# A change to a kernel

A Trainium2 kernel in raw Bass. Each change is traced through the code before it is run; then its result is given, and at the end why.

## The inputs

From the reference program:

~~~python
D_MODEL = 1024
BATCH = 1
SEQ = 256
DEPTH = 1
DEC_BATCH = 1
DEC_SEQ = 512
PAST_LEN = 128
RET_HEADS = 8
RET_DK = 64
RET_DV = 64
RET_WIDTH = RET_HEADS * RET_DV
RET_CHUNK = 128
ROPE_BASE = 10000.0
HG_HEADS = 4
HG_DK = 128
HG_DV = 128
HG_KDIM = HG_HEADS * HG_DK
HG_WIDTH = HG_HEADS * HG_DV
HG_CHUNK = 64
HG_SUB = 8
D_FF = 2816
CONV_W = 3
EPS = 1e-6
IN_SPLITS = (RET_HEADS * RET_DK, RET_HEADS * RET_DK, RET_WIDTH, RET_WIDTH,
             HG_KDIM, HG_KDIM, HG_KDIM, HG_WIDTH, HG_WIDTH, D_MODEL, D_MODEL)
D_IN = 2 * RET_HEADS * RET_DK + 2 * RET_WIDTH + 3 * HG_KDIM + 2 * HG_WIDTH + 2 * D_MODEL
F32 = jnp.float32
kernel_name = "hybrid_retention_hgrn2_convffn_encoder"
_drawn_inputs = setup_inputs
def setup_inputs(seed: int = 0) -> dict:
    key = jax.random.key(seed)
    ks = jax.random.split(key, 16)
    def dense(k, shape, fan_in):
        return jax.random.normal(k, shape, F32) * fan_in ** -0.5
    def gain(k, shape):
        return 1.0 + 0.02 * jax.random.normal(k, shape, F32)
    return {
        "x_prompt": jax.random.normal(ks[0], (BATCH, SEQ, D_MODEL), F32),
        "x_sample": jax.random.normal(ks[1], (DEC_BATCH, DEC_SEQ, D_MODEL), F32),
        "w_in": dense(ks[2], (DEPTH, D_MODEL, D_IN), D_MODEL),
        "lower_bounds": 0.1 * jax.random.normal(ks[3], (DEPTH + 1, 2, HG_KDIM), F32),
        "w_ret_norm": gain(ks[4], (DEPTH, RET_WIDTH)),
        "w_hg_norm": gain(ks[5], (DEPTH, HG_WIDTH)),
        "w_ret_up": dense(ks[6], (DEPTH, RET_WIDTH, D_MODEL), RET_WIDTH),
        "w_hg_up": dense(ks[7], (DEPTH, HG_WIDTH, D_MODEL), HG_WIDTH),
        "w_out": dense(ks[8], (DEPTH, D_MODEL, D_MODEL), D_MODEL),
        "norm_mix": gain(ks[9], (DEPTH, D_MODEL)),
        "norm_ffn": gain(ks[10], (DEPTH, D_MODEL)),
        "w_ffn_in": dense(ks[11], (DEPTH, D_MODEL, 2 * D_FF), D_MODEL),
        "conv_w": dense(ks[12], (DEPTH, CONV_W, D_FF), CONV_W),
        "conv_b": 0.01 * jax.random.normal(ks[13], (DEPTH, D_FF), F32),
        "w_ffn_down": dense(ks[14], (DEPTH, D_FF, D_MODEL), D_FF),
        "norm_final": gain(ks[15], (D_MODEL,)),
    }
def setup_inputs(seed=0):
    import zlib
    import numpy as np
    out = dict(_drawn_inputs(seed))
    spreads = {}
    factors = {'lower_bounds': 8.0,
     'w_ret_norm': 28.754,
     'w_hg_norm': 27.09,
     'norm_mix': 3.305,
     'norm_ffn': 14.338,
     'conv_b': 39.736,
     'norm_final': 8.191}
    for name, (base, spread) in spreads.items():
        noise = np.random.default_rng([zlib.crc32(name.encode()), seed]).standard_normal(out[name].shape)
        drawn = base * np.exp(spread * noise) if base else spread * noise
        out[name] = jnp.asarray(drawn.astype(out[name].dtype))
    for name, factor in factors.items():
        out[name] = (out[name] * factor).astype(out[name].dtype)
    return out
~~~

## The kernel

This version passes the check below. Parts that the changes do not touch are left out, as marked.

~~~python
from contextlib import ExitStack
import numpy as np
import concourse.bass as bass
from concourse import mybir
ALU = mybir.AluOpType
ACT = mybir.ActivationFunctionType
F32 = mybir.dt.float32
F32R = mybir.dt.float32r
U32 = mybir.dt.uint32
P = 128
D = 1024
KD = D // P
NS, NP = 512, 256
T = NS + NP
NT = T // P
# ... lines 16 to 20 left out
NF = FF // P
# ... lines 22 to 103 left out
V_MIX, V_FFN, V_GATE, V_CONV, V_LB = 0, 8, 16, 24, 24 + 4 * NF
# ... lines 105 to 125 left out
def build(nc, x_s, x_p, units, pairs, vec, w_final, ident_d, masks_d, rot_d, strips_d, y_s, y_p):
    with ExitStack() as ctx:
# ... lines 128 to 138 left out
        hn, x_in, xn, y32, junk = region(
            ("hn", [P, 2, KD, T], F32R),
            ("x_in", [P, NT, D], F32), ("xn0", [P, 2, D], F32), ("y32_0", [P, 2, D], F32), ("junk0", [P, D], F32))
# ... lines 142 to 174 left out
        x_ld = [sem(f"x_loaded{t}") for t in range(NT)]
# ... lines 176 to 291 left out
        def _(sp):
# ... lines 293 to 298 left out
            for t in range(NT):
                sp.dma_start(x_in[:, t, :], xs[t] if t < 4 else xp[t - 4]).then_inc(x_ld[t], 16)
            def mixer_loads(hd):
                for u in range(U_MIX):
                    load(hd * U_MIX + u, u % 2)
                    if u == 5:
                        after(sp, rp, 12 * hd)
                        src = strips_d[hd] if isinstance(hd, int) else strips_d[at(hd), :, :].rearrange("a p n -> (a p) n")
                        sp.dma_start(strips[:].rearrange("p a n -> p (a n)"), src).then_inc(strip_ld, 16)
            mixer_loads(0)
            with sp.Fori(1, HEADS_H) as hd:
                mixer_loads(hd)
            with sp.Fori(U_HG // 2, (U_O0 + 4) // 2) as i:
                load(2 * i, 0)
                load(2 * i + 1, 1)
            sp.wait_ge(unit_done, U_O0)
            sp.dma_start(h[:, 0:4, :], x_s.rearrange("(t p) d -> p t d", p=P)).then_inc(h_ld, 16)
            sp.dma_start(h[:, 4:6, :], x_p.rearrange("(t p) d -> p t d", p=P)).then_inc(h_ld, 16)
            with sp.Fori((U_O0 + 4) // 2, U_D // 2) as i:
                load(2 * i, 0)
                load(2 * i + 1, 1)
            for j in SEQ[:-2] + [SEQ[-1], SEQ[-2]]:
                b, prior = raw_of(j), prior_of(j)
                if j == 0:
                    sp.wait_ge(lo_split, U_D)
                elif j == 1:
                    sp.wait_ge(w_done, 2 * NT)
                elif prior is None:
                    sp.wait_ge(fdone, ORD[NF - 1, A11] + 1)
                else:
                    sp.wait_ge(flo, max(ORD[prior, A12], ORD[prior, S1]) + 1)
                sp.dma_start(raws[b][:, 0, :], pairs[j, 0]).then_inc(pu_ld[b], 16)
                if prior is not None:
                    sp.wait_ge(flo, ORD[prior, S3] + 1)
                sp.dma_start(raws[b][:, 1, 0:PIECE], pairs[j, 1][:, 0:PIECE]).then_inc(pw_ld[b], 16)
                if j == 1:
                    sp.dma_start(seconds[b], pairs[j, 0][:, 0:PIECE]).then_inc(b11_ld, 16)
                    sp.dma_start(fourth, pairs[j, 0][:, PIECE:UNIT]).then_inc(b21_ld, 16)
                if prior is not None:
                    sp.wait_ge(flo, ORD[prior, S4] + 1)
                sp.dma_start(raws[b][:, 1, PIECE:UNIT], pairs[j, 1][:, PIECE:UNIT]).then_inc(pv_ld[b], 16)
            sp.wait_ge(fdone, ORD[NF - 1, S4] + 1)
            sp.dma_start(wfin[:], w_final).then_inc(fin_ld, 16)
            ys = y_s.rearrange("(t p) d -> t p d", p=P)
            yp = y_p.rearrange("(t p) d -> t p d", p=P)
            for t in range(NT):
                sp.wait_ge(out_rdy0, t + 1)
                sp.wait_ge(out_rdy, t + 1)
                sp.dma_start(ys[t] if t < 4 else yp[t - 4], hw[:, t, :]).then_inc(out_st, 16)
            sp.wait_ge(out_st, 16 * NT)
        @blk.scalar
        def _(act):
            act.dma_start(vecs[:], vec).then_inc(vec_ld, 16)
            act.dma_start(ident[:], ident_d).then_inc(vec_ld, 16)
            def split_hi(n, slot):
                after(act, raw_ld[slot % 2], 8 * (n - slot % 2) + 16)
                after(act, unit_done, n - 3)
                act.activation(ring[:, 2 * slot:2 * slot + 2, 0, :], pieces(raw[:, slot % 2, :]), ACT.Copy).then_inc(hi_split, 1)
            def square(src, t, base, out):
                act.drain()
                act.activation(out, src, ACT.Square, accum_out=stat[:, 0, t:t + 1]).then_inc(sq_done, 1)
            def sqrt(t, base):
                act.wait_ge(var_done, base + t + 1)
                act.activation(stat[:, 2, t:t + 1], stat[:, 1, t:t + 1], ACT.Sqrt).then_inc(sd_done, 1)
            def norm_hi(t, base, y):
                act.wait_ge(y_done, base + t + 1)
                act.activation(hn[:, 0, :, t * P:(t + 1) * P], y[:, t % 2, :].rearrange("p (k n) -> p k n", k=KD),
# ... lines 366 to 381 stand in the diff
            act.dma_start(masks[:], masks_d).then_inc(mix_ld, 16)
            act.wait_ge(lb_max, 1)
            act.activation(lbt[:, 0:2, :], lb[:], ACT.Exp).then_inc(lb_exp, 1)
            def dense(u):
                return ps[:, 2 * (u % 2):2 * (u % 2) + 2, :].rearrange("p b n -> p (b n)")[:, 0:T]
            def pair(j):
                return ps[:, 4 + 2 * (j % 2):6 + 2 * (j % 2), :].rearrange("p b n -> p (b n)")
            def sigmoid(n, i, u):
                act.wait_ge(unit_done, n + 1)
                after(act, sc, i - 2)
                ins = act.activation(sig[:, u % 2, :], dense(u), ACT.Sigmoid)
                ins.then_inc(sg, 1)
                return ins
            def free_dense(u):
                act.drain().then_inc(dfree[u % 2], 1)
            def copy_y(hd, level):
                i = level.bit_length() - 1
                act.wait_ge(k_up, 9 * hd + 1 + i)
                act.wait_ge(mj, jobs_done(hd, "diag" if i == 0 else LEVELS[i - 1]))
                act.activation(strided(yc[:], 0, [[2 * level, T // (2 * level)], [level, 2], [1, level]]),
                               facing(tree_k[:], level, 0, T), ACT.Copy).then_inc(yc_done, 1)
            def swap(hd, u, i):
                act.wait_ge(unit_done, U_MIX * hd + u + 1)
                after(act, rot_done, 2 * hd + i)
                for q in range(4):
                    to = (q ^ 1) * 32
                    ins = act.activation(swp[to:to + 32, :], dense(u)[q * 32:q * 32 + 32, :], ACT.Copy)
                ins.then_inc(swap_done, 1)
            def turn_v(hd, u, job_before):
                act.wait_ge(unit_done, U_MIX * hd + u + 1)
                after(act, mj, job_before)
                act.activation(vT[:], dense(u), ACT.Copy).then_inc(vt_done, 1)
                free_dense(u)
            def move(hd, job):
                act.wait_ge(mj, jobs_done(hd, job))
                src = pair(JOBS.index(job))
                if job == "hgT":
                    act.activation(hv[:], src[:, 0:T], ACT.Copy).then_inc(mv, 1)
                elif job == "rvT":
                    act.activation(rv[:], src[:, 0:T], ACT.Copy).then_inc(mv, 1)
                elif job == "hgPV":
                    act.activation(otok[:, 0, :], src[:, 0:T], ACT.Copy).then_inc(mv, 1)
                elif job == "hoT":
                    tile = hd + HEADS_H - 1
                    dst, src, w = (oT[:, tile, :], src[:, 0:T], vecs[:, V_GATE + tile:V_GATE + tile + 1]) if isinstance(hd, int) else (
                        oT[:, at(tile), :], src[:, None, 0:T], vecs[:, bass.ds(V_GATE + tile, 1)])
                    act.activation(dst, src, ACT.Copy, scale=w).then_inc(mv, 1)
                elif job == 128:
                    for off, m in ((P, 0), (NS, 1)):
                        act.activation(strided(pt[:], off, [[2 * NS + 2 * P, 2], [1, P]]),
                                       strided(src, m * P, [[2 * P, 2], [1, P]]), ACT.Copy)
                    act.activation(pt[:, 4 * NS + P:4 * NS + 3 * P], src[:, NS:NS + 2 * P], ACT.Copy).then_inc(mv, 1)
                else:
                    act.activation(strided(pt[:], 2 * P, [[NS, 2], [1, 2 * P]]),
                                   strided(src, 0, [[2 * P, 2], [1, 2 * P]]), ACT.Copy)
                    act.activation(strided(pt[:], 2 * NS, [[NS, 2], [1, 2 * P]]),
                                   strided(src, 4 * P, [[2 * P, 2], [1, 2 * P]]), ACT.Copy).then_inc(mv, 1)
            def ret_hi(hd):
                act.wait_ge(rot_done, 2 * hd + 2)
                after(act, rpv, 12 * hd)
                for a in range(2):
                    own = slice(64 * a, 64 * a + 64)
                    for to in (0, 64):
                        act.activation(kdup[to:to + 64, a, :], kT[own, :], ACT.Copy)
                    ins = act.activation(qsplit[own, a, :], qT[own, :], ACT.Copy)
# ... lines 447 to 455 left out
            def mixer(hd, first):
# ... lines 457 to 459 left out
                split_hi(n + 2, 2)
                sigmoid(n, 4 * hd + 1, 0)
                free_dense(0)
                split_hi(n + 3, 3)
                sigmoid(n + 1, 4 * hd + 2, 1)
                free_dense(1)
                split_hi(n + 4, 0)
# ... lines 467 to 470 left out
                split_hi(n + 5, 1)
# ... lines 472 to 476 left out
                split_hi(n + 6, 2)
# ... lines 478 to 481 left out
                split_hi(n + 7, 3)
# ... lines 483 to 486 left out
                split_hi(n + 8, 0)
# ... lines 488 to 491 left out
                split_hi(n + 9, 1)
# ... lines 493 to 498 left out
            split_hi(U_HG + 2, 2)
            sigmoid(U_HG, 17, 0)
            split_hi(U_HG + 3, 3)
            sigmoid(U_HG + 1, 18, 1)
            split_hi(U_HG + 4, 0)
# ... lines 504 to 506 left out
            split_hi(U_HG + 5, 1)
# ... lines 508 to 516 left out
            with act.Fori(0, 2) as i2:
                for jj in range(4):
                    n = U_UP + 12 * i2 + 3 * jj
                    j = 4 * i2 + jj
                    split_hi(n + 2, (3 * jj + 2) % 4)
                    sigmoid(n, 20 + 2 * j + 1, 0)
                    free_dense(0)
                    split_hi(n + 3, (3 * jj + 3) % 4)
                    sigmoid(n + 1, 20 + 2 * j + 2, 1)
                    free_dense(1)
                    split_hi(n + 4, (3 * jj + 4) % 4)
                    act.wait_ge(m32, j + 1)
                    act.activation(merged[:, 0, at(j), :], tg[:, None, 0, :], ACT.Copy).then_inc(mhi, 1)
            for n in range(U_O0, U_O1):
                split_hi(n + 2, (n + 2) % 4)
            split_hi(U_O1 + 2, 2)
            split_hi(U_O1 + 3, 3)
# ... lines 534 to 589 left out
            def centre(i):
# ... lines 591 to 599 left out
                act.activation(cb[:, HALF:T], bank, ACT.Identity, bias=b, scale=w)
                act.activation(cb[:, 0:HALF], u2[:, i % 2, 0:HALF], ACT.Identity, bias=b, scale=w).then_inc(c_done, 1)
# ... lines 602 to 667 left out
                if hi == NF:
                    hi_upto(PLACE[down_pair(qs[-1]), A11] + 6)
                    gelu(hi - 1)
                    gate_hi(NF - 1)
                for n, x in enumerate(DOWN[d]):
                    hi_upto(PLACE[down_pair(qs[-1]), x] + 6)
                    if n == 1 and hi < NF:
                        gelu(hi - 1)
                    if n == 2 and hi < NF:
                        gate_hi(hi - 1)
                    if hi == NF and n == 2:
                        act.wait_ge(fdone, ORD[NF - 1, S4] + 1)
                        for t in range(3):
                            act.wait_ge(h_up, down_base(d) + 3 + t + 1)
                            squares(t, early(t), stat[:, 4, t:t + 1]).then_inc(half_sq, 1)
            base, order = down_base(len(STAGES) - 1), DOWN[-1]
            for t in range(3):
                act.wait_ge(h_up, base + 3 * order.index(S4) + t + 1)
                squares(t, late(t), stat[:, 0, t:t + 1]).then_inc(sq_done, 1)
            act.wait_ge(var_done, 2 * NT + 1)
            act.activation(stat[:, 2, 0:3], stat[:, 1, 0:3], ACT.Sqrt).then_inc(sd_done, 1)
            act.wait_ge(root_done, 1)
            act.wait_ge(weighed, 3)
            for t in range(3):
                act.activation(hw[:, t, early(t)], hw[:, t, early(t)], ACT.Copy, scale=stat[:, 3, t:t + 1]).then_inc(out_rdy0, 1)
            for t in range(3, NT):
                act.wait_ge(h_up, base + 3 * order.index(S3) + t - 3 + 1)
                squares(t, early(t), stat[:, 4, t:t + 1]).then_inc(half_sq, 1)
            for t in range(3, NT):
                act.wait_ge(h_up, base + 18 + t - 3 + 1)
                squares(t, late(t), stat[:, 0, t:t + 1]).then_inc(sq_done, 1)
                act.wait_ge(var_done, 2 * NT + 1 + t - 3 + 1)
                act.activation(stat[:, 2, t:t + 1], stat[:, 1, t:t + 1], ACT.Sqrt).then_inc(sd_done, 1)
                act.wait_ge(root_done, 1 + t - 3 + 1)
                act.wait_ge(weighed, 6 + t - 3 + 1)
                act.activation(hw[:, t, early(t)], hw[:, t, early(t)], ACT.Copy, scale=stat[:, 3, t:t + 1]).then_inc(out_rdy0, 1)
        @blk.vector
        def _(dve):
            def split_lo(n, slot):
                after(dve, hi_split, n + 1)
                dve.tensor_tensor(ring[:, 2 * slot:2 * slot + 2, 1, :], pieces(raw[:, slot % 2, :]),
                                  ring[:, 2 * slot:2 * slot + 2, 0, :].bitcast(F32), ALU.subtract).then_inc(lo_split, 1)
            def variance(t, base):
                dve.wait_ge(sq_done, base + t + 1)
                dve.tensor_scalar(stat[:, 1, t:t + 1], stat[:, 0, t:t + 1], 1.0 / D, EPS, ALU.mult,
                                  ALU.add).then_inc(var_done, 1)
            def scale(src, t, base, out):
                dve.wait_ge(sd_done, base + t + 1)
                dve.reciprocal(stat[:, 3, t:t + 1], stat[:, 2, t:t + 1])
                dve.drain()
                if t >= 2:
                    dve.wait_ge(tr_done, base + t - 1)
                dve.tensor_scalar(out[:, t % 2, :], src, stat[:, 3, t:t + 1], None, ALU.mult).then_inc(xn_done, 1)
            def weigh(t, base, col, bank, y):
                dve.wait_ge(tr_done, base + t + 1)
                y = y[:, t % 2, :].rearrange("p (k n) -> p k n", k=KD)
                dve.tensor_tensor(y,
                                  ps[:, bank:bank + 2, :].rearrange("p b (k n) -> p (b k) n", n=P),
                                  vecs[:, col:col + KD, None].broadcast_to([P, KD, P]), ALU.mult).then_inc(y_done, 1)
            def norm_low(t, base, y):
                dve.wait_ge(yhi_done, base + t + 1)
                y = y[:, t % 2, :].rearrange("p (k n) -> p k n", k=KD)
                dve.tensor_tensor(hn[:, 1, :, t * P:(t + 1) * P], y,
                                  hn[:, 0, :, t * P:(t + 1) * P].bitcast(F32), ALU.subtract).then_inc(ylo_done, 1)
                dve.drain()
# ... lines 733 to 750 stand in the diff
            dve.tensor_tensor(lb[:], lrow, lbt[:, 2:3, :].broadcast_to([P, 2, 8]), ALU.subtract).then_inc(lb_max, 1)
            dve.wait_ge(lb_exp, 1)
            dve.tensor_tensor(lbt[:, 2, :], lbt[:, 0, :], lbt[:, 1, :], ALU.add)
            dve.drain()
            dve.reciprocal(lbt[:, 1, :], lbt[:, 2, :])
            dve.drain()
            dve.tensor_tensor(lb[:, 0, :], lbt[:, 0, :], lbt[:, 1, :], ALU.mult)
            dve.drain()
            dve.tensor_scalar(lb[:, 1, :], lb[:, 0, :], -1.0, 1.0, ALU.mult, ALU.add)
            dve.drain()
            def dense(u):
                return ps[:, 2 * (u % 2):2 * (u % 2) + 2, :].rearrange("p b n -> p (b n)")[:, 0:T]
            def pair(j):
                return ps[:, 4 + 2 * (j % 2):6 + 2 * (j % 2), :].rearrange("p b n -> p (b n)")
            def decay(pr, i):
                a, m = divmod(i, 6)
                dve.wait_ge(rs, 12 * pr + i + 1)
                if i >= 4:
                    dve.wait_ge(rpv, 12 * pr + i - 3)
                width = NS if m < 4 else NP
                c0 = STRIP - NS - P * (m % 4)
                dve.tensor_tensor(pt[:, (i % 4) * NS:(i % 4) * NS + width], ps[:, 4 + i % 2, 0:width],
                                  strips[:, a, c0:c0 + width], ALU.mult).then_inc(rp, 1)
            def ret_gate(i, u):
                dve.wait_ge(sg, i)
                dve.tensor_tensor(rgate[:], dense(u), sig[:, u % 2, :], ALU.mult).then_inc(sc, 1)
                dve.drain().then_inc(dfree[u % 2], 1)
            def hg_gate(hd, u):
                dve.wait_ge(sg, 17 + hd)
                dve.tensor_tensor(sig[:, u % 2, :], dense(u), sig[:, u % 2, :], ALU.mult)
                dve.drain().then_inc(dfree[u % 2], 1)
                dve.wait_ge(mv, moved_to(hd + 1, "hoT"))
                dve.tensor_tensor(oT[:, HEADS_H + hd, :], oT[:, HEADS_H + hd, :], sig[:, u % 2, :], ALU.mult).then_inc(sc, 1)
            groups = ((otok[:, 0, :].rearrange("p (c e) -> p c e", e=P), osq[:, 0, :].rearrange("p (c e) -> p c e", e=P), 0, NT, P),
                      (otok[:, 1, :].rearrange("p (c e) -> p c e", e=DK_R), osq[:, 1, :].rearrange("p (c e) -> p c e", e=DK_R), NT, 3 * NT, DK_R))
            def head_squares(pr):
                dve.wait_ge(sqh, pr + 1)
                for _, square, c0, c1, _ in groups:
                    dve.tensor_reduce(hstat[:, 2, c0:c1], square, mybir.AxisListType.X, ALU.add)
                dve.drain()
                for _, _, c0, c1, width in groups:
                    ins = dve.tensor_scalar(hstat[:, 0, c0:c1], hstat[:, 2, c0:c1], 1.0 / width, EPS, ALU.mult, ALU.add)
                ins.then_inc(veps, 1)
            def head_norm(pr):
                dve.wait_ge(sdh, pr + 1)
                dve.reciprocal(hstat[:, 2, :], hstat[:, 1, :])
                dve.drain()
                for out, _, c0, c1, width in groups:
                    dve.tensor_tensor(out, out, hstat[:, 2, c0:c1, None].broadcast_to([P, c1 - c0, width]),
                                      ALU.mult).then_inc(normed, 1)
            def ret_finish(hd):
                dve.wait_ge(mj, jobs_done(hd, "roT"))
                pr = hd - 1
                if isinstance(hd, int):
                    dve.scalar_tensor_tensor(out=oT[:, pr, :], in0=pair(1)[:, 0:T], scalar=vecs[:, V_GATE + pr:V_GATE + hd],
                                             in1=rgate[:], op0=ALU.mult, op1=ALU.mult).then_inc(mg, 1)
                else:
                    dve.scalar_tensor_tensor(out=oT[:, at(pr), :], in0=pair(1)[:, None, 0:T],
                                             scalar=vecs[:, bass.ds(V_GATE + pr, 1)], in1=rgate[:, None, :],
                                             op0=ALU.mult, op1=ALU.mult).then_inc(mg, 1)
                dve.drain()
            def forget(hd, d):
                c = 4 * d + hd
                cols = (lb[:, 1, c:c + 1], lb[:, 0, c:c + 1]) if isinstance(c, int) else (lb[:, 1, at(c)], lb[:, 0, at(c)])
                dve.wait_ge(sg, 4 * hd + 1 + d)
# ... lines 816 to 877 left out
            def mixer(hd, first):
# ... lines 879 to 881 left out
                split_lo(n + 2, 2)
# ... lines 883 to 891 left out
                split_lo(n + 3, 3)
# ... lines 893 to 896 left out
                split_lo(n + 4, 0)
# ... lines 898 to 903 left out
                split_lo(n + 5, 1)
# ... lines 905 to 910 left out
                split_lo(n + 6, 2)
# ... lines 912 to 919 left out
                split_lo(n + 7, 3)
# ... lines 921 to 926 left out
                split_lo(n + 8, 0)
                merge(hd, 64)
                update(hd, 128)
                split_lo(n + 9, 1)
# ... lines 931 to 935 left out
            split_lo(U_HG + 2, 2)
# ... lines 937 to 943 left out
            split_lo(U_HG + 3, 3)
# ... lines 945 to 947 left out
            split_lo(U_HG + 4, 0)
# ... lines 949 to 951 left out
            split_lo(U_HG + 5, 1)
# ... lines 953 to 960 left out
            with dve.Fori(0, 2) as i2:
                for jj in range(4):
                    n = U_UP + 12 * i2 + 3 * jj
                    j = 4 * i2 + jj
                    split_lo(n + 2, (3 * jj + 2) % 4)
                    split_lo(n + 3, (3 * jj + 3) % 4)
                    split_lo(n + 4, (3 * jj + 4) % 4)
# ... lines 968 to 982 left out
            for n in range(U_O0, U_O1):
                split_lo(n + 2, (n + 2) % 4)
            split_lo(U_O1 + 2, 2)
# ... lines 986 to 989 left out
            split_lo(U_O1 + 3, 3)
# ... lines 991 to 1186 left out
                        dve.scalar_tensor_tensor(out=stat[:, 1, 0:3], in0=stat[:, 0, 0:3], scalar=1.0 / D, in1=stat[:, 5, 0:3],
                                                 op0=ALU.mult, op1=ALU.add).then_inc(var_done, 1)
                        dve.wait_ge(sd_done, 2 * NT + 1)
                        dve.reciprocal(stat[:, 3, 0:3], stat[:, 2, 0:3]).then_inc(root_done, 1)
                        dve.wait_ge(root_done, 1)
                        for t in range(3):
                            dve.tensor_scalar(hw[:, t, late(t)], hw[:, t, late(t)], stat[:, 3, t:t + 1], None, ALU.mult).then_inc(out_rdy, 1)
                    elif x == S3:
                        dve.drain()
                        for t in range(3, NT):
                            dve.tensor_tensor(hw[:, t, early(t)], h[:, t, early(t)], wfin[:, early(t)], ALU.mult).then_inc(weighed, 1)
                        dve.wait_ge(half_sq, NT)
                        dve.tensor_scalar(stat[:, 5, 3:NT], stat[:, 4, 3:NT], 1.0 / D, EPS, ALU.mult, ALU.add).then_inc(half_var, 1)
            for t in range(3, NT):
                down_sums(d, hi, qs, A22, (t - 3,))
                dve.drain()
                dve.tensor_tensor(hw[:, t, late(t)], h[:, t, late(t)], wfin[:, late(t)], ALU.mult).then_inc(weighed, 1)
                dve.wait_ge(sq_done, 2 * NT + t + 1)
                dve.wait_ge(half_var, 2)
                dve.tensor_scalar(stat[:, 1, t:t + 1], stat[:, 0, t:t + 1], 1.0 / D, stat[:, 5, t:t + 1], ALU.mult,
                                  ALU.add).then_inc(var_done, 1)
                dve.wait_ge(sd_done, 2 * NT + 1 + t - 3 + 1)
                dve.reciprocal(stat[:, 3, t:t + 1], stat[:, 2, t:t + 1]).then_inc(root_done, 1)
                dve.wait_ge(root_done, 1 + t - 3 + 1)
                dve.tensor_scalar(hw[:, t, late(t)], hw[:, t, late(t)], stat[:, 3, t:t + 1], None, ALU.mult).then_inc(out_rdy, 1)
        @blk.gpsimd
        def _(pool):
            def blocks(t):
                return t.rearrange("p (a n) -> p a n", a=HK)
            r = raws[raw_of(0)]
            b11, b21, b12, b22 = (blocks(r[:, a, b * PIECE:b * PIECE + PIECE]) for a in range(2) for b in range(2))
            pool.wait_ge(mlo, KD)
            pool.wait_ge(pu_ld[raw_of(0)], 16)
            pool.wait_ge(pw_ld[raw_of(0)], 16)
            pool.wait_ge(pv_ld[raw_of(0)], 16)
            pool.tensor_tensor(FIRST[S1], b12, b11, ALU.add).then_inc(first_sum, 1)
            pool.wait_ge(first_sum, 1)
            pool.tensor_tensor(FIRST[S2], b22, FIRST[S1], ALU.add).then_inc(first_sum, 1)
            pool.tensor_tensor(b12, b22, b12, ALU.add).then_inc(first_sum, 1)
            pool.wait_ge(first_sum, 2)
            pool.tensor_tensor(FIRST[A22], b21, FIRST[S2], ALU.add).then_inc(first_sum, 1)
            pool.wait_ge(y_done, NT + 2)
            for x in SUMS:
                combine_tokens(pool, 0, x, s_done, 0)
            sum_weights(pool, 1, S3)
            sum_weights(pool, 1, S1)
            b = raw_of(1)
            pool.wait_ge(b11_ld, 16)
            pool.wait_ge(t_sum[S3][b], 16)
            pool.dma_start(seconds[b], raws[b][:, 1, 0:PIECE], accum_op=ALU.add).then_inc(second_sum, 16)
            pool.wait_ge(b21_ld, 16)
            pool.wait_ge(second_sum, 16)
            pool.dma_start(fourth, seconds[b], accum_op=ALU.add).then_inc(t_sum[A22][b], 16)
            for j, x in SUMMED:
                if j > 1:
                    sum_weights(pool, j, x)
        @blk.tensor
        def _(pe):
            def transposes(src, bank, t, base):
                pe.wait_ge(xn_done, base + t + 1)
                for k in range(KD):
                    ins = pe.transpose(ps[:, bank + k // 4, (k % 4) * P:(k % 4 + 1) * P],
                                       src[:, t % 2, k * P:(k + 1) * P], ident[:])
                ins.then_inc(tr_done, 1)
            pe.wait_ge(vec_ld, 32)
            def first_transposes(t):
# ... lines 1253 to 1259 stand in the diff
                    w = ring[:, piece, a, w0:w1]
                    x = m[:, b, mt, cols[0]:cols[1]]
                    ins = pe.matmul(out, w if stationary_w else x, x if stationary_w else w,
                                    start=start and i == 0, stop=stop and i == 2)
                return ins
            def part(n, slot, bank, i):
                if i == 0:
                    pe.wait_ge(lo_split, n + 1)
                (c0, w), ks = (GROUPS[0], range(2 * i, 2 * i + 2)) if i < 4 else (GROUPS[1], range(4 * (i - 4), 4 * (i - 4) + 4))
                for k in ks:
                    ins = passes(ps[:, bank + (i >= 4), 0:w], 2 * slot + k // HK, k % HK * P, k % HK * P + P, hn, k, (c0, c0 + w),
                                 k == 0, k == KD - 1)
                if i == 5:
                    ins.then_inc(unit_done, 1)
            def banks(j):
                return 4 + 2 * (j % 2)
            def score(pr, i):
                a, m = divmod(i, 6)
                c0, w = GROUPS[m // 4]
                if i >= 2:
                    pe.wait_ge(rp, 12 * pr + i - 1)
                pe.matmul(ps[:, 4 + i % 2, 0:w], kdup[:, a, m * P:(m + 1) * P], qsplit[:, a, c0:c0 + w],
                          start=True, stop=False)
                pe.matmul(ps[:, 4 + i % 2, 0:w], klow[:, a, m * P:(m + 1) * P], qsplit[:, a, c0:c0 + w],
                          start=False, stop=True).then_inc(rs, 1)
            def values(pr, i):
                a, m = divmod(i, 6)
                c0, w = GROUPS[m // 4]
                pe.wait_ge(rp, 12 * pr + i + 1)
                for c in range(w // P):
                    col = c * P + 64 * a
                    ins = pe.matmul(ps[:, 6 + m // 4, col:col + 64], pt[:, (i % 4) * NS + c * P:(i % 4) * NS + (c + 1) * P],
                                    rv[:, m * P + 64 * a:m * P + 64 * a + 64], start=a == 0 and m in (0, 4) and c == 0,
                                    stop=m in (3, 5), skip_group_check=True)
                ins.then_inc(rpv, 1)
            def retention_start(pr):
                pe.wait_ge(kq_lo, pr + 1)
                pe.wait_ge(mv, moved_to(pr, "rvT"))
                score(pr, 0)
                score(pr, 1)
            def retention_part(pr, i):
                values(pr, i)
                if i + 2 < 12:
                    score(pr, i + 2)
            def job(hd, what, first=False):
                j = JOBS.index(what)
                b = banks(j)
                if j == 0:
                    pe.wait_ge(rp, 12 * hd)
                elif j == 1:
                    pe.wait_ge(ro, hd)
                elif first and j < 4:
                    pe.wait_ge(y_done, NT)
                elif JOBS[j - 2] in MERGED:
                    pe.wait_ge(mg, merged_to(hd, JOBS[j - 2]))
                else:
                    pe.wait_ge(mv, moved_to(hd, JOBS[j - 2]))
                out = lambda c0, w: psf[:, b * 512 + c0:b * 512 + c0 + w]
                tok = lambda c: (c * P, (c + 1) * P)
                if what == "diag":
                    pe.wait_ge(qk_done, hd + 1)
                    for c in range(NT):
                        ins = pe.matmul(out(c * P, P), yc[:, c * P:(c + 1) * P], qh[:, c * P:(c + 1) * P], start=True, stop=True)
                elif what in ("hoT", "roT"):
                    x = ("hoT", "roT").index(what)
                    pe.wait_ge(normed, 2 * hd - 1 + x)
                    for c in range(NT):
                        ins = pe.transpose(out(c * P, P), otok[:, x, c * P:(c + 1) * P], ident[:])
                elif what in ("hgT", "rvT"):
                    pe.wait_ge(vt_done, 2 * hd + (1 if what == "hgT" else 2))
                    for c in range(NT):
                        ins = pe.transpose(out(c * P, P), vT[:, c * P:(c + 1) * P], ident[:])
                elif what == "hgPV":
                    pe.wait_ge(mg, merged_to(hd, 64))
                    pe.wait_ge(mv, moved_to(hd, 256))
                    for c in range(NT):
                        keys = range(4) if c < 4 else range(4, 6)
                        for m in keys:
                            s0 = m * NS + c * P if m < 4 else 4 * NS + (m - 4) * NP + (c - 4) * P
                            ins = pe.matmul(out(c * P, P), pt[:, s0:s0 + P], hv[:, m * P:(m + 1) * P],
                                            start=m == keys[0], stop=m == keys[-1])
                elif what < 128:
                    i = what.bit_length() - 1
                    pe.wait_ge(yc_done, 7 * hd + i + 1)
                    pe.wait_ge(q_up, 9 * hd + 1 + i)
                    for c in range(NT):
                        ins = pe.matmul(out(c * P, P), yc[:, c * P:(c + 1) * P], facing(tree_q[:], what, c * P, P),
                                        start=True, stop=True)
                else:
                    i = what.bit_length() - 1
                    pe.wait_ge(q_up, 9 * hd + 1 + i)
                    pe.wait_ge(k_up, 9 * hd + 1 + i)
                    cb_ = what // P
                    for m in range(NT if what == 128 else 4):
                        right = (m // cb_) % 2
                        q0 = (m // (2 * cb_)) * 2 * what + (0 if right else what)
                        ins = pe.matmul(out(m * what, what), tree_k[:, right, m * P:(m + 1) * P],
                                        tree_q[:, 1 - right, q0:q0 + what], start=True, stop=True)
                ins.then_inc(mj, 1)
            WHEN = {(3, 5): "diag", (4, 1): 1, (4, 3): 2, (4, 5): 4, (5, 0): "hgT", (5, 2): 8,
                    (5, 4): 16, (6, 0): 32, (6, 2): 64, (6, 5): 128, (7, 1): 256, (7, 3): "hgPV", (7, 5): "rvT"}
            def mixer_part(hd, first, u, i):
                k = 6 * u + i
                if not first and k == 1:
                    retention_start(hd - 1)
                if not first and 2 <= k < 14:
                    retention_part(hd - 1, k - 2)
                if not first and (u, i) == (3, 2):
                    job(hd, "hoT")
                    job(hd, "roT")
                if u > 3 or (u, i) == (3, 5):
                    if (u, i) in WHEN:
                        job(hd, WHEN[u, i], first)
            def first_units():
                for c in range(NT // 2):
                    for u in range(2):
                        if c == 0:
                            pe.wait_ge(lo_split, u + 1)
                        if u == 0:
                            pe.wait_ge(ylo_done, 2 * c + 2)
                        c0 = 2 * c * P
                        bank = 2 * u + c // 2
                        for k in range(KD):
                            ins = passes(ps[:, bank, c0 % NS:c0 % NS + 2 * P], 2 * u + k // HK, k % HK * P, k % HK * P + P, hn, k,
# ... lines 1384 to 1391 stand in the diff
                for u in range(2 if first else 0, U_MIX):
                    after(pe, dfree[u % 2], 4 * hd + u // 2)
                    for i in range(6):
                        part(U_MIX * hd + u, u % 4, 2 * (u % 2), i)
                        mixer_part(hd, first, u, i)
            mixer(0, True)
            with pe.Fori(1, HEADS_H) as hd:
                mixer(hd, False)
            for u in range(HEADS_H):
                pe.wait_ge(dfree[u % 2], 16 + u // 2)
                for i in range(6):
                    part(U_HG + u, u, 2 * (u % 2), i)
                    if (u, i) != (3, 5):
                        mixer_part(HEADS_H, False, u, i)
            with pe.Fori(0, 2) as i2:
                for jj in range(4):
                    n = U_UP + 12 * i2 + 3 * jj
                    j = 4 * i2 + jj
                    for u in range(2):
                        pe.wait_ge(dfree[u], 18 + j)
                        for i in range(6):
                            part(n + u, (3 * jj + u) % 4, 2 * u, i)
                    pe.wait_ge(lo_split, n + 3)
                    pe.wait_ge(glo, KD)
                    pe.wait_ge(upf, j + 1)
                    for kind in range(2):
                        for b, (c0, w) in enumerate(GROUPS):
                            for k in range(4 * kind, 4 * kind + 4):
                                ins = passes(ps[:, 4 + 2 * kind + b, 0:w], 2 * ((3 * jj + 2) % 4) + k // HK, k % HK * P,
                                             k % HK * P + P, gated, k, (c0, c0 + w), k % 4 == 0, k % 4 == 3)
                    ins.then_inc(unit_done, 1)
            def rows(n, k2, m, mt, t, bank, start, stop):
                return passes(ps[:, bank, :], 2 * n % 8 + k2, 0, PIECE, m, mt, (t * P, (t + 1) * P), start, stop, stationary_w=False)
            pe.wait_ge(dfree[0], 26)
            pe.wait_ge(dfree[1], 26)
            for k in range(KD):
                n = U_O0 + k // 2
                if k % 2 == 0:
                    pe.wait_ge(lo_split, n + 1)
                pe.wait_ge(mlo, k + 1)
                for t in range(NT):
                    if k == 0 and t == 4:
                        pe.wait_ge(upf, KD + 1)
                    ins = rows(n, k % 2, merged, k, t, t, k == 0, k == KD - 1)
                    if k == KD - 1:
                        ins.then_inc(w_done, 1)
                if k == KD - 1:
                    pe.drain().then_inc(unit_done, 1)
                elif k % 2 == 1:
                    ins.then_inc(unit_done, 1)
            def second_transposes(o):
                if o > 0:
                    pe.wait_ge(y_done, NT + o)
                transposes(hxn, 4, o, NT)
            for o, t in enumerate(TILES2):
                if o >= 2:
                    pe.wait_ge(h_up, o - 1)
                for k in range(KD):
                    n = U_O1 + k // 2
                    if o == 0 and k % 2 == 0:
                        pe.wait_ge(lo_split, n + 1)
                    ins = rows(n, k % 2, merged, k, t, (6 + o) % 8, k == 0, k == KD - 1)
                    if o == NT - 1 and k % 2 == 1 and k < KD - 1:
                        ins.then_inc(unit_done, 1)
                ins.then_inc(w_done, 1)
# ... lines 1457 to 1616 left out
~~~

## The check

Each version is built for the chip and then run in the instruction-level simulator with its race detector on. The run must end, and the outputs must be finite and agree with the reference within bounds. A version can fail by a data race, a semaphore race, a deadlock, NaN or inf, wrong values, a read of memory that it has not written, or a refusal by the build. The simulator fills memory that was never written with NaN and refuses most reads of bytes that still belong to an earlier tile.

## Change 1, to the kernel above

~~~diff
--- before.py
+++ after.py
@@ -366,16 +366,24 @@
                                ACT.Copy).then_inc(yhi_done, 1)
             act.wait_ge(seeded, 1)
             act.activation(hstat[:, 1, 0:1], hstat[:, 0, 0:1], ACT.Sqrt)
-            for t in range(-3, NT):
-                if t + 3 < NT:
-                    act.wait_ge(x_ld[t + 3], 16)
-                    square(x_in[:, t + 3, :], t + 3, 0, junk[:])
-                if 0 <= t + 2 < NT:
+            def first_square(t):
+                act.wait_ge(x_ld[t], 16)
+                square(x_in[:, t, :], t, 0, junk[:])
+            first_square(0)
+            for t in range(3):
+                first_square(t + 1)
+                sqrt(t, 0)
+            first_square(4)
+            norm_hi(0, 0, y32)
+            sqrt(3, 0)
+            split_hi(0, 0)
+            norm_hi(1, 0, y32)
+            split_hi(1, 1)
+            first_square(5)
+            for t in range(2, NT):
+                norm_hi(t, 0, y32)
+                if t < 4:
                     sqrt(t + 2, 0)
-                if t >= 0:
-                    norm_hi(t, 0, y32)
-                if t in (0, 1):
-                    split_hi(t, t)
             act.wait_ge(yhi_done, NT)
             act.wait_ge(ylo_done, NT)
             act.dma_start(rot[:], rot_d).then_inc(mix_ld, 16)
@@ -733,18 +741,34 @@
             dve.memset(hstat[:, 0, 0:1], 1.0).then_inc(seeded, 1)
             for a in range(2):
                 dve.memset(klow[64 - 64 * a:128 - 64 * a, a, :].bitcast(F32), 0.0)
+            def first_scale(t):
+                scale(x_in[:, t, :], t, 0, xn)
+            def first_weigh(t):
+                weigh(t, 0, V_MIX, 4 + 2 * (t % 2), y32)
+            variance(0, 0)
+            for t in range(2):
+                variance(t + 1, 0)
+                first_scale(t)
             dve.wait_ge(vec_ld, 32)
-            for t in range(-2, NT + 1):
-                if t + 2 < NT:
-                    variance(t + 2, 0)
-                if 0 <= t + 1 < NT:
-                    scale(x_in[:, t + 1, :], t + 1, 0, xn)
-                if 0 <= t < NT:
-                    weigh(t, 0, V_MIX, 4 + 2 * (t % 2), y32)
-                if t > 0:
-                    norm_low(t - 1, 0, y32)
-                if t in (1, 2):
-                    split_lo(t - 1, t - 1)
+            first_weigh(0)
+            variance(3, 0)
+            first_scale(2)
+            first_weigh(1)
+            norm_low(0, 0, y32)
+            split_lo(0, 0)
+            norm_low(1, 0, y32)
+            split_lo(1, 1)
+            first_scale(3)
+            first_weigh(2)
+            variance(4, 0)
+            norm_low(2, 0, y32)
+            variance(5, 0)
+            for t in (4, 5):
+                first_scale(t)
+                first_weigh(t - 1)
+                norm_low(t - 1, 0, y32)
+            first_weigh(5)
+            norm_low(5, 0, y32)
             lrow = vecs[:, V_LB:V_LB + 16].rearrange("p (r c) -> p r c", r=2)
             dve.tensor_tensor(lbt[:, 2, :], lrow[:, 0, :], lrow[:, 1, :], ALU.max)
             dve.drain()
@@ -1253,7 +1277,7 @@
                 if t >= 2:
                     pe.wait_ge(y_done, t - 1)
                 transposes(xn, 4 + 2 * (t % 2), t, 0)
-            for t in range(4):
+            for t in range(3):
                 first_transposes(t)
             def passes(out, piece, w0, w1, m, mt, cols, start, stop, stationary_w=True):
                 for i, (a, b) in enumerate(((0, 0), (0, 1), (1, 0))):
@@ -1384,8 +1408,8 @@
                                          (c0, c0 + 2 * P), k == 0, k == KD - 1)
                         if c == NT // 2 - 1:
                             ins.then_inc(unit_done, 1)
-                        if c == 0:
-                            first_transposes(4 + u)
+                        if c == 0 or (c, u) == (1, 0):
+                            first_transposes(3 + 2 * c + u)
             def mixer(hd, first):
                 if first:
                     first_units()
~~~

### Trace

1. Hunks in order.
   - ACT prologue: reorders `square`, `sqrt`, `norm_hi` and `split_hi(0/1)`. It touches `x_in`, `junk`, `stat`, `y32`, `hn`, `ring` and `sq_done`, `sd_done`, `yhi_done`, `hi_split`.
   - DVE prologue: reorders `variance`, `scale`, `weigh`, `norm_low` and `split_lo(0/1)`, and moves `dve.wait_ge(vec_ld, 32)` behind two scales. It touches `stat`, `xn`, `y32`, `hn` and PSUM banks 4 to 7.
   - PE: three transposes up front instead of four.
   - `first_units`: transposes 3 and 4 now follow c=0, and transpose 5 follows (c,u)=(1,0).

2. Queues unrolled.
   - ACT: sq0, sq1, sqrt0, sq2, sqrt1, sq3, sqrt2, sq4, hi0, sqrt3, split_hi0, hi1, split_hi1, sq5, hi2, sqrt4, hi3, sqrt5, hi4, hi5.
   - DVE: var0, var1, scale0, var2, scale1, vec_ld wait, weigh0, var3, scale2, weigh1, low0, split_lo0, low1, split_lo1, scale3, weigh2, var4, low2, var5, scale4, weigh3, low3, scale5, weigh4, low4, weigh5, low5.
   - PE: tr0, tr1, tr2, c0u0, tr3, c0u1, tr4, c1u0, tr5, c1u1, c2u0, c2u1. The index `3 + 2 * c + u` gives 3, 4, 5.
   - Each per-tile kind appears six times on its queue, in tile order.

3. Do the counts still name the right tile? `sq_done`, `var_done`, `sd_done`, `xn_done`, `tr_done`, `y_done`, `yhi_done` and `ylo_done` each rise once per tile. One engine raises each of them, in the order 0 to 5. Thus `base + t + 1` still means tile t. `hi_split` and `lo_split` rise for unit 0 and then unit 1. Every `x_ld[t]` is its own semaphore, so a later load cannot meet an earlier wait.

4. Can the start hang? var0 needs sq0. sqrt0 needs var0. scale0 needs sqrt0, and var1 ahead of it needs sq1, which ACT issues before sqrt0. scale1 needs sqrt1, which needs var2 complete; DVE issues var1, scale0, var2, scale1, and sq2 precedes sqrt1. That closes. weigh0 needs `tr_done` 1, from tr0 after `xn_done` 1 and `vec_ld`. The two `vec_ld` DMAs were issued at the head of the ACT queue.

5. Can the middle hang? var3 needs sq3, which ACT issues before sqrt2. sqrt2 needs var2 only. scale2 needs sqrt2 and `tr_done` 1. weigh1 needs tr1. hi0 needs `y_done` 1 and sq4 needs only a load, so ACT reaches sqrt3, and var3 is already behind DVE. split_hi0 needs its weight load. The body of `load` is left out, but neither it nor the x loads ahead of it is changed. low0 needs hi0, split_lo0 needs split_hi0, low1 needs hi1, and hi1 needs weigh1, which DVE issued earlier. split_lo1 needs split_hi1. scale3 needs `sd_done` 4 (sqrt3) and `tr_done` 2. weigh2 needs `tr_done` 3: tr2 waits for `y_done` 1 and `xn_done` 3, both met.

6. The end, where transposes interleave with matmuls, is the suspicious part: could c1u0's `ylo_done` wait stand before a transpose that low3 needs?
   - c0u0 waits `lo_split` 1 and `ylo_done` 2; low1 is ahead of everything later on DVE.
   - tr3 waits `y_done` 2 and `xn_done` 4 (scale3). c0u1 waits `lo_split` 2.
   - tr4 waits `y_done` 3 and `xn_done` 5 (scale4).
   - hi2 follows sq5 and needs weigh2. sqrt4 follows hi2 and needs var4, which DVE issues right after weigh2. low2 needs hi2. var5 needs sq5. scale4 needs sqrt4 and `tr_done` 3.
   - weigh3 needs `tr_done` 4, from tr3. hi3 follows, then low3, giving `ylo_done` 4.
   - c1u0 waits exactly `ylo_done` 4, whose producers are tr0 to tr3, all ahead of it on PE. No cycle.
   - scale5 needs sqrt5 (after hi3, var5 done) and `tr_done` 4. weigh4 needs `tr_done` 5, from tr4, ahead of c1u0.
   - hi4 and low4 follow. tr5 waits `y_done` 4 and `xn_done` 6, both already issued on DVE ahead of weigh5. weigh5 takes `tr_done` 6. hi5 and low5 bring `ylo_done` to 6, freeing c2u0. The chain ends.

7. `y32` has two halves; does weigh(t) now overrun a reader of tile t-2? low0 and low1 both precede weigh2, low2 precedes weigh4 and low3 precedes weigh5. weigh3 follows low1. Each `norm_low(t)` waits `yhi_done >= t + 1`, so ACT's read of that half is complete too, and `norm_low` ends in `dve.drain()`. Its own read after weigh(t) goes through `y_done` and `yhi_done`, so the Trainium skill's warning that a DVE drain gap does not secure a same-engine read does not bite here.

8. `xn` halves: scale(t) with t >= 2 waits `tr_done >= t - 1`, meaning transposes t-2 have completed. scale1 now runs before weigh0, but writes half 1, which has no earlier reader. Inside `scale`, the reciprocal, drain, use sequence is unchanged. In `stat`, every tile has its own column.

9. PSUM: tr(t) uses banks 4/5 for even t and 6/7 for odd t; `first_transposes` waits `y_done >= t - 1`. tr3 thus follows weigh1's read, tr4 follows weigh2's and tr5 follows weigh3's. The interleaved matmuls target bank `2 * u + c // 2`: 0 for c=0 and 1, then 1 for u=0; 2 and 3 for u=1. The Trainium skill makes collisions a matter of bank and quadrant; DVE's reads in banks 4 to 7 do not meet these. Does c1's start clear c0's bits in bank 0? Yes, but c0's group was complete after its k loop, so nothing accumulates there again. tr5 between c1u0 and c1u1 lies between complete groups.

10. `hn`: c1 reads tiles 2 and 3 after `ylo_done` 4, which through low3 and its `yhi_done` wait covers both levels. Concurrent hi4/low4 write columns 512 and up. Could `hn` overlay `x_in`? `region` is left out. In the old order hi0 already wrote all eight `hn` rows before sq4 and sq5 read `x_in`, so the passing version rules out that sharing; no new pairing arises from sq5 moving further back.

11. `ring` and `raw`: split_lo0 waits `hi_split` 1, and PE waits `lo_split` 1 and 2 at c=0. Later splits for units 2 and 3 come after the whole prologue on both engines. `junk` is written by ACT alone, with `act.drain()` before each square. The moved `vec_ld` wait still precedes weigh0, the first shown DVE read of `vecs`; `scale` reads none.

12. New names: `first_square`, `first_scale` and `first_weigh` wrap existing calls with the old operands, so no operand rule changes. `first_transposes` is defined ahead of `first_units`. ACT's following waits on `yhi_done` and `ylo_done` NT still reach 6, and `job(..., first)` still waits `y_done` NT before taking banks 4 to 7.

13. Weighing: no fault is found. The riskiest new placement is tr5 behind c1u0; its cycle is closed because `ylo_done` 4 needs only tr0 to tr3, and its bank reuse is closed by `pe.wait_ge(y_done, t - 1)`. Arithmetic is unchanged, so the version is expected to pass.

Verdict before the run: it passes the check (chance of passing: 95 in 100).

### Result

The version passed the check. It also gave the right result on a Trainium2 chip.

## Why change 1 passed

A near version deadlocked:

~~~text
DeadlockException: Deadlock detected!
simulate(): machine quiescent with 47 timeline(s) still parked — deadlock:
  core 0 I-2530: parked on SemWait { wait: SyncWait { sync_type: semaphore, id: 125, ant_name: Some("yhi_done"), wait_mode: sem_ge_imm, wait_value: Some(3), wait_reg: None }, receive_overhead_ns: 7 }
  core 0 I-463: parked on SemWait { wait: SyncWait { sync_type: semaphore, id: 120, ant_name: Some("var_done"), wait_mode: sem_ge_imm, wait_value: Some(5), wait_reg: None }, receive_overhead_ns: 8 }
[cut]
~~~

From that version to this one:

~~~diff
--- before.py
+++ after.py
@@ -381,9 +381,8 @@
             split_hi(1, 1)
             first_square(5)
-            sqrt(4, 0)
-            norm_hi(2, 0, y32)
-            sqrt(5, 0)
-            for t in range(3, NT):
+            for t in range(2, NT):
                 norm_hi(t, 0, y32)
+                if t < 4:
+                    sqrt(t + 2, 0)
             act.wait_ge(yhi_done, NT)
             act.wait_ge(ylo_done, NT)
@@ -762,7 +761,8 @@
             first_scale(3)
             first_weigh(2)
+            variance(4, 0)
             norm_low(2, 0, y32)
+            variance(5, 0)
             for t in (4, 5):
-                variance(t, 0)
                 first_scale(t)
                 first_weigh(t - 1)
~~~

The easiest place to break is the crossing of tile 4's variance with tile 2's low part. ACT needs `var_done` 5 for `sqrt(4, 0)`; DVE needs `yhi_done` 3, raised by `norm_hi(2, 0, y32)`, for `norm_low(2, 0, y32)`.

The near version put `sqrt(4, 0)` before `norm_hi(2, 0, y32)` on ACT, while DVE reached `norm_low(2, 0, y32)` before `variance(t, 0)` with t = 4. Each engine stood on a wait whose increment lay behind the other's wait. The message shows both: `yhi_done` wait_value 3 and `var_done` wait_value 5. It prints no engine names; the counts match these two calls.

This version breaks the cycle twice. `norm_hi(t, 0, y32)` with t = 2 now precedes `sqrt(t + 2, 0)` and needs only `first_weigh(2)`, already ahead on DVE. `variance(4, 0)` now precedes `norm_low(2, 0, y32)` and needs only square 4. By the code either move alone would break this cycle (not run). The near version held a second cycle of the same kind behind it: `sqrt(5, 0)` stood before tile 3's `norm_hi` on ACT, and tile 3's `norm_low` stood before tile 5's `variance` on DVE. So `sqrt` 5 or `variance` 5 had to move as well. The next crossing closes as well: `variance(5, 0)` needs only square 5, `sqrt` 5 follows `norm_hi` 3, and that needs weigh 3, hence scale 4 and `sqrt` 4, all earlier.

The deciding rule comes from the code: each engine passes its waits in program order, so no wait may precede what its producer needs.

The trace in hindsight. The forecast was right. Step 6 decided it: "hi2 follows sq5 and needs weigh2. sqrt4 follows hi2 and needs var4, which DVE issues right after weigh2" is the crossing that deadlocked in the near version. Three details are false, and none changes the verdict. Step 4 says that sqrt1 needs var2, but `sqrt(1, 0)` waits for `var_done` 2, which tile 1's variance raises. Step 8 says that scale1 now runs before weigh0, but the old loop had that order too. Step 10 speaks of sq5 moving further back, but sq5 still stands right after `split_hi(1, 1)`; the square that moved against the high parts is sq4, now ahead of hi0. Step 13 named tr5 behind c1u0 as the riskiest placement; that closure recounts correctly (`ylo_done` 4 needs tr0 to tr3), but the near run points to var4 against low2. Step 5 rested on the left-out body of `load`, and step 10 inferred the layout from the passing order because `region` is left out. The pass settles both doubts for the simulator, and the chip run gave the right result too.

To carry over. When a software pipeline across two in-order engines is reordered by hand, pair each wait with its producer and check that nothing ahead of the producer waits on something behind that wait, especially where tile t+2's statistics cross tile t's finishing steps.
